# A change to a kernel

A Trainium2 kernel in Tile for eight cores. Each change is traced through the code before it is run; then its result is given, and at the end why.

## The inputs

From the reference program:

~~~python
D_MODEL = 1024
BATCH = 1
SEQ = 512
DEPTH = 1
NSA_WIDTH = D_MODEL // 2
POOL_WIDTH = D_MODEL // 4
SGU_WIDTH = D_MODEL // 4
MIX_WIDTH = NSA_WIDTH + POOL_WIDTH + SGU_WIDTH
NSA_HEADS = 8
NSA_KV_GROUPS = 2
HEADS_PER_GROUP = NSA_HEADS // NSA_KV_GROUPS
HEAD_DIM = NSA_WIDTH // NSA_HEADS
KV_WIDTH = NSA_KV_GROUPS * HEAD_DIM
GATE_WIDTH = NSA_HEADS * 3
CMP_STRIDE = 16
CMP_LEN = 2 * CMP_STRIDE
CMP_HIDDEN = 2 * HEAD_DIM
SEL_BLOCK = 64
SEL_TOPK = 16
N_LOCAL_SEL = 2
SEL_RATIO = SEL_BLOCK // CMP_STRIDE
SEL_AGG = (1.0, 2.0, 2.0, 2.0, 1.0)
FORCE_SCORE = 1e9
WINDOW = 512
Q_BLOCK = 128
REL_BUCKETS = 32
REL_MAX_DIST = 1024
POOL_WINDOWS = (2, 4, 8, 16)
POOL_GROUPS = len(POOL_WINDOWS)
POOL_CH = POOL_WIDTH // POOL_GROUPS
SGU_GROUPS = 4
SGU_CH = SGU_WIDTH // SGU_GROUPS
SGU_CHUNK = 128
IN_WIDTHS = (NSA_WIDTH, KV_WIDTH, KV_WIDTH, KV_WIDTH, KV_WIDTH, KV_WIDTH, KV_WIDTH,
             GATE_WIDTH, POOL_WIDTH, SGU_WIDTH, SGU_WIDTH)
MEM_LEN = 256
def setup_float32(seed: int = 0) -> dict:
    key = jax.random.key(0)
    ks = iter(jax.random.split(key, 40))
    def nrm(shape, scale):
        return jax.random.normal(next(ks), shape, F32) * scale
    def gain(shape):
        return 1.0 + 0.1 * jax.random.normal(next(ks), shape, F32)
    L, D, H2 = DEPTH, D_MODEL, 2 * FFN_HIDDEN
    return {
        'x': nrm((BATCH, SEQ, D), 1.0),
        'mem': nrm((BATCH, MEM_LEN, D), 1.0),
        'rel_bias': nrm((REL_BUCKETS, NSA_HEADS), 0.2),
        'mix_norm_pre': gain((L, D)),
        'mix_norm_post': gain((L, D)),
        'w_in': nrm((L, D, IN_WIDTH), D ** -0.5),
        'cmp_pos': nrm((L, 2, CMP_LEN, HEAD_DIM), 0.1),
        'cmp_w1': nrm((L, 2, CMP_LEN, HEAD_DIM, CMP_HIDDEN), (CMP_LEN * HEAD_DIM) ** -0.5),
        'cmp_b1': nrm((L, 2, CMP_HIDDEN), 0.01),
        'cmp_w2': nrm((L, 2, CMP_HIDDEN, HEAD_DIM), CMP_HIDDEN ** -0.5),
        'cmp_b2': nrm((L, 2, HEAD_DIM), 0.01),
        'pool_w': nrm((L, POOL_GROUPS, POOL_CH, POOL_CH), POOL_CH ** -0.5),
        'pool_scale': gain((L, POOL_WIDTH)),
        'sgu_norm_g': gain((L, SGU_WIDTH)),
        'sgu_norm_b': nrm((L, SGU_WIDTH), 0.01),
        'sgu_w': nrm((L, SGU_GROUPS, SGU_CHUNK, SGU_CHUNK), SGU_CHUNK ** -0.5),
        'sgu_b': gain((L, SGU_GROUPS, SGU_CHUNK)),
        'w_out': nrm((L, MIX_WIDTH, D), MIX_WIDTH ** -0.5),
        'mem_norm_pre': gain((L, D)),
        'mem_norm_kv': gain((L, D)),
        'mem_norm_post': gain((L, D)),
        'w_mq': nrm((L, D, D), D ** -0.5),
        'w_mk': nrm((L, D, D), D ** -0.5),
        'w_mv': nrm((L, D, D), D ** -0.5),
        'w_mo': nrm((L, D, D), D ** -0.5),
        'ffn_norm_pre': gain((L, D)),
        'ffn_norm_post': gain((L, D)),
        'w_up': nrm((L, D, H2), D ** -0.5),
        'conv_w': nrm((L, CONV_WIDTH, H2), CONV_WIDTH ** -0.5),
        'conv_b': nrm((L, H2), 0.01),
        'w_down': nrm((L, FFN_HIDDEN, D), FFN_HIDDEN ** -0.5),
    }
def setup_float32(seed=0):
    import zlib
    import numpy as np
    out = dict(_drawn_inputs(seed))
    spreads = {}
    factors = {'cmp_b1': 23.272, 'cmp_b2': 8.0, 'sgu_norm_b': 8.0, 'conv_b': 8.0}
    for name, (base, spread) in spreads.items():
        noise = np.random.default_rng([zlib.crc32(name.encode()), seed]).standard_normal(out[name].shape)
        drawn = base * np.exp(spread * noise) if base else spread * noise
        out[name] = __import__('jax').numpy.asarray(drawn.astype(out[name].dtype))
    for name, factor in factors.items():
        out[name] = (out[name] * factor).astype(out[name].dtype)
    return out
def setup_inputs():
    return {k: jnp.asarray(v).astype(jnp.bfloat16) for k, v in setup_float32(0).items()}
~~~

## The kernel

This version passes the check below. Parts that the changes do not touch are left out, as marked.

~~~python
import numpy as np
import ml_dtypes
from concourse import mybir
import concourse.bass as bass
F32 = mybir.dt.float32
BF = mybir.dt.bfloat16
AF = mybir.ActivationFunctionType
ALU = mybir.AluOpType
AX = mybir.AxisListType
GROUPS = [list(range(8))]
NEG = -1.0e30
EPS = 1e-6
WINS = (2, 4, 8, 16)
ORDER = (
    "pc S31 kvc S32 R31 R32 Z2 HK X31 sr X32 sx dw xw1 bx xw0 S21 g1 gw0 S22 S11 S12 g2 V0 R12 g3 V1 gw1 "
    "vs0 V2 g4 vs1 V3 vs2 R21 kc R22 S01 kv S02 R11 vs3 Z1 sc R01 cT ge W0 X21 R02 ge1 cX C3 X22 T31 cC "
    "T30 X12 X11 W1 C2 X01 X02 C1 E30 C0 T20 gl T10 E31 T21 T00 E21 tc E00 P30 P31 pb P21 P00 ws pd wT "
    "E20 bn E10 dT ms ln Z5 P10 tE vn P20 mr oP po pm oE pe xo mS xT md y0 mp0 mp1 mg0 mp2 mg1 mp3 mg3 "
    "mg2 Z1 y1 kk q1 u1 n1 kA kq r1 vx ks u2 "
).split()
def input_shard_spec():
    c = ("core_a", "core_b", "hbm")
    return {
        "rel_bias": (None, c),
        "w_mk": (None, None, c),
        "w_mv": (None, None, c),
    }
def _bf(a):
    return np.ascontiguousarray(a.astype(np.float32)).astype(ml_dtypes.bfloat16)
def _bucket(d):
    if d < 16:
        return d
    th = [16, 21, 27, 35, 46, 59, 77, 99, 128, 166, 216, 280, 363, 470]
    return 16 + sum(d >= t for t in th) - 1
# ... lines 35 to 70 left out
def kernel(tc, ins, outs):
# ... lines 72 to 78 left out
    scratch = nc.dram_tensor("revscr", [128, 640], BF)
    ET = mybir.EngineType
    est = contextlib.ExitStack()
    with tc.sbuf_pool(name="sb", bufs=1) as sb, \
            tc.tile_pool(name="ps", bufs=8, space=bass.MemoryType.PSUM) as psp, \
            tc.manual_schedule(engines={ET.PE, ET.Activation, ET.DVE, ET.SP, ET.Pool}):
        eb = est.enter_context(tc.sbuf_pool(name="eb", bufs=1))
        def bank(name):
            return psp.tile([128, 512], F32, tag="b", name=name)
        mm = nc.tensor.matmul
        act = nc.scalar.activation
        V = nc.vector
        G = nc.gpsimd
        paced = []
        def load(out, in_, depth=0):
            inst = nc.sync.dma_start(out=out, in_=in_)
            if depth and len(paced) >= depth:
                tc.add_manual_dep(inst.ins, paced[-depth].ins.name,
                                  mybir.DependencyInfo(mybir.DependencyClass.Sync, mybir.DependencyReason.DATA), reason="paced loads")
            if depth:
                paced.append(inst)
            return inst
        nc.scalar.preload_act_table_set("natural_log_exp_and_others")
        pid = nc.sync.partition_id()
        g = pid // 4
        par = (pid % 2) * 64
        win = ins["w_in"][0]
        x = ins["x"][0]
        ca = sb.tile([128, 128], BF, name="ca")
        ident = ca[:]
        cb = sb.tile([128, 384], BF, name="cb")
        pairs = cb[:, 0:128]
        esel = cb[0:4, 128:384]
        veca = sb.tile([8, 128], BF, name="veca")
        vec = sb.tile([128, 128], BF, name="vec")
        xt01 = eb.tile([128, 2, 1024], BF, tag="xs", name="xt01")
        xt = [xt01[:, i, :] for i in range(2)] + [eb.tile([128, 1024], BF, name=f"xt{i}") for i in range(2, 4)]
        wA = eb.tile([128, 8, 4, 64], BF, name="wA")
        wV = eb.tile([128, 8, 131], BF, name="wV")
        wQ = eb.tile([128, 8, 64], BF, name="wQ")
        w1 = eb.tile([128, 32, 128], BF, name="w1")
        rb0 = sb.tile([33, 1], BF, name="rb0")
        oh = eb.tile([33, 640], BF, name="oh")
        vm = sb.tile([128, 4], F32, name="vm")
        pos = sb.tile([32, 2, 64], BF, name="pos")
        w2 = sb.tile([128, 2, 64], BF, name="w2")
        b2v = sb.tile([1, 64], BF, name="b2v")
        xw = eb.tile([128, 1024], BF, name="xw")
        tab = eb.tile([128, 320], BF, name="tab")
        wP = eb.tile([128, 8, 768], BF, name="wP")
        mt = eb.tile([128, 2, 1024], BF, name="mt")
        wmk = eb.tile([128, 8, 128], BF, name="wmk")
        wmv = eb.tile([128, 8, 128], BF, name="wmv")
        wsl = eb.tile([64, 4, 128], BF, name="wsl")
        bs = sb.tile([4, 64], BF, name="bs")
        pw = sb.tile([128, 2, 64], BF, name="pw")
        sgb = eb.tile([128, 2, 256], BF, name="sgb")
        wos = sb.tile([128, 4, 1024], BF, name="wos")
        won = sb.tile([128, 4, 1024], BF, name="won")
        wmq = sb.tile([128, 8, 1024], BF, name="wmq", tag="wmq")
        wmo = sb.tile([128, 8, 1024], BF, name="wmo")
        cv = sb.tile([8, 352], BF, name="cv")
        gfin = sb.tile([128, 512], BF, name="gfin")
        mkall = sb.tile([128, 8, 256], BF, name="mkall")
        mvall = sb.tile([128, 8, 256], BF, name="mvall")
        oall = sb.tile([128, 8, 64], BF, name="oall")
        h3all = [sb.tile([128, 8, 4, 64], BF, name=f"h3all{h}") for h in range(2)]
        actall = [sb.tile([128 if j < 2 else 96, 8, 64], BF, name=f"actall{j}") for j in range(3)]
        fin = [sb.tile([128, 8, 256], BF, name=f"fin{j}") for j in range(2)]
# ... lines 148 to 154 left out
        def kvcols(j):
            return win[:, bass.ds(g * 64 + (512 + j * 128), 64)].rearrange("(k p) d -> p k d", p=128)
        G.memset(vec[:], 0.0)
        for n, nm in enumerate(["mix_norm_pre", "mix_norm_post", "mem_norm_pre", "mem_norm_kv", "mem_norm_post", "ffn_norm_pre"]):
            if n and n != 3:
                G.dma_start(out=vec[n * 8:(n + 1) * 8, :], in_=ins[nm][0].rearrange("(k p) -> k p", p=128))
        gkv = sb.tile([128, 8], BF, name="gkv")
        G.dma_start(out=gkv[:], in_=ins["mem_norm_kv"][0].rearrange("(p k) -> p k", k=8))
        G.dma_start(out=vec[48:50, :], in_=ins["pool_scale"][0].rearrange("(k p) -> k p", p=128))
        G.dma_start(out=vec[50:52, :], in_=ins["cmp_b1"][0])
        G.dma_start(out=vec[52:53, 0:64], in_=ins["cmp_b2"][0, 0:1, :])
        G.dma_start(out=pos[:], in_=ins["cmp_pos"][0].rearrange("a l d -> l a d"))
        G.dma_start(out=w2[:], in_=ins["cmp_w2"][0].rearrange("a h d -> h a d"))
        G.dma_start(out=b2v[:], in_=ins["cmp_b2"][0, 1:2, :])
        G.dma_start(out=vm[:], in_=d_vm[:, :])
        def loads_b():
            load(wQ[:], win[:, bass.ds(pid * 64, 64)].rearrange("(k p) d -> p k d", p=128))
            load(wA[:, :, 0, :], kvcols(0))
            load(wA[:, :, 1, :], kvcols(1))
            load(xw[64:128, :], x[bass.ds(pid * 64, 64), :], 4)
            load(xw[0:64, :], x[bass.ds(((pid + 7) % 8) * 64, 64), :], 4)
            for h in range(2):
                for a in range(2):
                    load(w1[a * 64:(a + 1) * 64, h * 16:(h + 1) * 16, :], ins["cmp_w1"][0, a, h * 16:(h + 1) * 16].rearrange("l d h -> d l h"), 4)
            for n, j in enumerate([3, 5]):
                load(wV[:, :, n * 64:(n + 1) * 64], kvcols(j))
            load(wV[:, :, 128:131], win[:, bass.ds(pid * 3 + 1280, 3)].rearrange("(k p) d -> p k d", p=128))
            for t in range(2):
                load(mt[:, t, :], ins["mem"][0][t * 128:(t + 1) * 128, :], 4)
            for h in range(4):
                load(wP[:, h * 2:(h + 1) * 2, :], win[h * 256:(h + 1) * 256, 1304:2072].rearrange("(k p) d -> p k d", p=128), 4)
            load(tab[:], d_tab[bass.ds(pid * 128, 128), :])
            load(wmk[:], ins["w_mk"][0].rearrange("(p k) d -> p k d", p=128), 4)
            load(wmv[:], ins["w_mv"][0].rearrange("(p k) d -> p k d", p=128), 4)
            sguw = ins["sgu_w"][0].rearrange("h t s -> t h s")
            load(wsl[:, :, 0:64], sguw[bass.ds(par, 64), :, 0:64])
            load(wsl[:, :, 64:128], sguw[bass.ds(par, 64), :, bass.ds(par, 64)])
            load(bs[:], ins["sgu_b"][0][:, bass.ds(par, 64)])
            for half in range(2):
                load(cv[half * 4:half * 4 + 3, :], ins["conv_w"][0][:, bass.ds(pid * 352 + half * 2816, 352)])
                load(cv[half * 4 + 3:half * 4 + 4, :], ins["conv_b"][:, bass.ds(pid * 352 + half * 2816, 352)])
            wout = ins["w_out"][0]
            for q in range(4):
                load(wos[:, q:q + 1, :], wout[512 + q * 128:512 + (q + 1) * 128, :].rearrange("(k p) n -> p k n", p=128), 4)
            for q in range(4):
                load(won[:, q:q + 1, :], wout[q * 128:(q + 1) * 128, :].rearrange("(k p) n -> p k n", p=128), 4)
            for q in range(8):
                load(wmq[:, q:q + 1, :], ins["w_mq"][0][q * 128:(q + 1) * 128, :].rearrange("(k p) n -> p k n", p=128), 4)
            for q in range(8):
                load(wmo[:, q:q + 1, :], ins["w_mo"][0][q * 128:(q + 1) * 128, :].rearrange("(k p) n -> p k n", p=128), 4)
        ones = sb.tile([128, 128], BF, name="ones")
        V.memset(ones[:], 1.0)
        warm = sb.tile([128, 512], BF, name="warm")
        V.memset(warm[:], 0.0)
        wb = bank("wb")
        def spin(n, cols=512, src=None):
            lw = warm[:, 0:128] if src is None else src
            for _ in range(n):
                mm(wb[:, 0:cols], lhsT=lw, rhs=warm[:, 0:cols], start=True, stop=True)
        epst = sb.tile([128, 2], F32, name="epst")
        V.memset(epst[:, 0:1], EPS)
        V.memset(epst[:, 1:2], -2.772588722239781)
        rbx = eb.tile([33, 128], BF, name="rbx")
        V.memset(rbx[32:33, :], NEG)
        P0 = sb.tile([128, 4, 32], BF, name="P0")
        V.memset(P0[:], 0.0)
        def bc(v, n):
            return v.unsqueeze(2).to_broadcast([128, v.shape[1], n])
        ss = sb.tile([128, 8], F32, name="ss")
        lnt = sb.tile([128, 8], F32, name="lnt")
        rs = sb.tile([128, 8], F32, name="rs")
        gm = sb.tile([128, 8], F32, name="gm")
        def sumsq(src, i, on_act):
            junk = eb.tile([128, 1024], BF, tag=f"junk{int(on_act)}", name="junk")
            if on_act:
                act(junk[:], src, AF.Square, accum_out=ss[:, i:i + 1])
            else:
                V.tensor_tensor_reduce(junk[:], src, src, 1.0, 0.0, ALU.mult, ALU.add, ss[:, i:i + 1])
        def rstd(i, j):
            act(lnt[:, i:j], ss[:, i:j], AF.Ln, scale=1.0 / 1024, bias=epst[:, 0:1])
            act(rs[:, i:j], lnt[:, i:j], AF.Exp, scale=-0.5)
        def rdiag(i):
            dg = sb.tile([128, 128], BF, name=f"dg{i}")
            V.tensor_scalar(dg[:], ident, scalar1=rs[:, i:i + 1], scalar2=None, op0=ALU.mult)
            return dg
        spin(5)
        V.tensor_copy(rbx[0:32, :], rb0[0:32, :].to_broadcast([32, 128]))
        r1 = bank("r1")
        mm(r1[:], lhsT=rbx[:], rhs=oh[:, 0:512], start=True, stop=True)
        r2 = bank("r2")
        mm(r2[:, 0:128], lhsT=rbx[:], rhs=oh[:, 512:640], start=True, stop=True)
# ... lines 246 to 248 left out
        rev = eb.tile([128, 640], BF, name="rev")
        act(rev[:, 0:512], r1[:], AF.Copy)
        act(rev[:, 512:640], r2[:, 0:128], AF.Copy)
        load(scratch[:, :], rev[:])
        load(wA[:, :, 2, :], kvcols(2))
        load(wA[:, :, 3, :], kvcols(4))
        T = sb.tile([128, 512], BF, name="T")
        sk = scratch[:, :]
        load(T[:], bass.AP(sk.tensor, 127, [[639, 128], [1, 512]]))
        loads_b()
        def fold(t, w):
            G.tensor_tensor(t, t, gm[:, 4:8].unsqueeze(2).to_broadcast([128, 4, w]), op=ALU.mult)
        sqq = sb.tile([128, 3, 64], F32, name="sqq")
        def sumsq_pool(src, i):
            sqp = eb.tile([128, 1024], F32, tag="xs", name="sqp")
            G.tensor_tensor(sqp[:], src, src, op=ALU.mult)
            for w in (512, 256, 128, 64):
                dst = sqq[:, i - 4, :] if w == 64 else sqp[:, 0:w]
                G.tensor_tensor(dst, sqp[:, 0:w], sqp[:, w:2 * w], op=ALU.add)
        fold(wA[:, 4:8, 2, :], 64)
        G.dma_start(out=cb[:], in_=d_ca[:, 128:512])
        fold(wA[:, 4:8, 3, :], 64)
        G.dma_start(out=pw[0:64, :, :], in_=ins["pool_w"][0].rearrange("(q a) c d -> a c q d", a=2)[0])
        fold(wQ[:, 4:8, :], 64)
        G.dma_start(out=pw[64:128, :, :], in_=ins["pool_w"][0].rearrange("(q a) c d -> a c q d", a=2)[1])
        G.dma_start(out=sgb[:, 0, :], in_=ins["sgu_norm_g"][0:1, :].to_broadcast([128, 256]))
        fold(wA[:, 4:8, 0, :], 64)
        G.dma_start(out=sgb[:, 1, :], in_=ins["sgu_norm_b"][0:1, :].to_broadcast([128, 256]))
# ... lines 277 to 284 left out
        gx = eb.tile([128, 8, 512], BF, name="gx")
        pk = bank("pk")
        pq = bank("pq")
        def proj_kq(h):
            ts = slice(h * 256, (h + 1) * 256)
            for k in range(8):
                mm(pk[:, ts], lhsT=wA[:, k, 2:4, :].rearrange("p a d -> p (a d)"), rhs=gx[:, k, ts], start=(k == 0 and h == 0), stop=(k == 7), skip_group_check=True)
        def proj_q(h):
            ts = slice(h * 256, (h + 1) * 256)
            for k in range(8):
                for a in range(2):
                    mm(pq[a * 64:(a + 1) * 64, ts], lhsT=wQ[:, k, :], rhs=gx[:, k, ts], start=(k == 0 and h == 0), stop=(k == 7), skip_group_check=True)
        for i in range(4):
            ti = slice(i * 128, (i + 1) * 128)
            for h in range(2):
                xp = bank("xp")
                for k in range(4):
                    kk = h * 4 + k
                    mm(xp[:, k * 128:(k + 1) * 128], lhsT=xt[i][:, kk * 128:(kk + 1) * 128], rhs=ident, start=(k == 0), stop=(k == 3), skip_group_check=True)
                if h == 0:
                    V.tensor_tensor(gx[:, 0:4, ti], xp[:].rearrange("p (k t) -> p k t", k=4), bc(gm[:, 0:4], 128), op=ALU.mult)
# ... lines 306 to 311 left out
        junk3 = eb.tile([128, 512], BF, name="junk3")
        junk4 = eb.tile([128, 512], BF, name="junk4")
        V.tensor_tensor_reduce(junk3[:], xt[3][:, 0:512], xt[3][:, 0:512], 1.0, 0.0, ALU.mult, ALU.add, ss[:, 3:4])
        act(junk4[:], xt[3][:, 512:1024], AF.Square, accum_out=ss[:, 7:8])
        V.tensor_tensor(ss[:, 3:4], ss[:, 3:4], ss[:, 7:8], op=ALU.add)
        spin(3)
        proj_kq(0)
# ... lines 319 to 325 left out
        vT = sb.tile([128, 64], F32, name="vT")
        G_POST, G_MEM, G_KV, G_MPOST, G_FFN = [vT[:, n * 8:(n + 1) * 8] for n in range(1, 6)]
        posT = sb.tile([128, 32], BF, name="posT")
        V.tensor_copy(vT[:], pvv[:, 0:64])
        V.tensor_copy(posT[:], pp[:, 0:32])
        gkvf = sb.tile([128, 8], F32, name="gkvf")
        V.tensor_copy(gkvf[:], gkv[:])
        G_KV = gkvf[:]
# ... lines 334 to 338 left out
        rbc = eb.tile([128, 512], F32, name="rbc")
        act(rbc[:], rbp[:], AF.Copy)
        kT = sb.tile([128, 512], BF, name="kT")
        qT = sb.tile([128, 512], BF, name="qT")
        V.tensor_mul(kT[:], pk[:], rbc[:])
        V.scalar_tensor_tensor(qT[:], pq[:], 0.125, rbc[:], op0=ALU.mult, op1=ALU.mult)
        vsb = sb.tile([128, 4, 2, 2, 64], BF, name="vsb")
        gsb = sb.tile([128, 4, 3], F32, name="gsb")
        ge = sb.tile([128, 4, 3], F32, name="ge")
        ge1 = sb.tile([128, 4, 3], F32, name="ge1")
        mxs = sb.tile([128, 4, 3], F32, name="mxs")
        sms = sb.tile([128, 4, 3], F32, name="sms")
        cfs = sb.tile([128, 4, 3], F32, name="cfs")
        rcs = sb.tile([128, 4, 3], F32, name="rcs")
        kvc = eb.tile([128, 512], BF, name="kvc")
        b1 = sb.tile([128, 2], F32, name="b1")
        xh = sb.tile([128, 62], F32, name="xh")
        gt = sb.tile([128, 62], F32, name="gt")
        gh = sb.tile([128, 62], BF, name="gh")
        kcT = sb.tile([64, 31], BF, name="kcT")
        vc = sb.tile([31, 2, 64], BF, name="vc")
        sxc = sb.tile([128, 4, 32], F32, name="sxc")
        osb = sb.tile([128, 512], BF, name="osb")
        gw = eb.tile([128, 8, 128], BF, name="gw")
        psb = sb.tile([128, 256], BF, name="psb")
        vg = sb.tile([128, 256], BF, name="vg")
        ug = sb.tile([128, 128], BF, name="ug")
        bst = sb.tile([128, 6], F32, name="bst")
        bmv = sb.tile([128, 2], F32, name="bmv")
        lnv = sb.tile([128, 2], F32, name="lnv")
        mixT = sb.tile([128, 4, 64], BF, name="mixT")
        dT = sb.tile([128, 2, 64], BF, name="dT")
        wsT = sb.tile([128, 4, 64], BF, name="wsT")
        vn = [sb.tile([128, 256], BF, name=f"vn{e}") for e in range(3)]
        xT = sb.tile([128, 8, 64], BF, name="xT")
        xTg = sb.tile([128, 8, 64], BF, name="xTg")
        mg = eb.tile([128, 8, 256], BF, name="mg")
        kvs = [sb.tile([128, 256], BF, name=f"kvs{e}") for e in range(2)]
        B = {}
        D = {}
        U = {}
        def unit(name):
            def reg(fn):
                U[name] = fn
                return fn
            return reg
        def values(i):
            pv = B[f"pv{i}"] = bank("pv")
            for k in range(8):
                mm(pv[:, 0:131], lhsT=gx[:, k, i * 128:(i + 1) * 128], rhs=wV[:, k, :], start=(k == 0), stop=(k == 7))
        def values_out(i):
            pv = B[f"pv{i}"]
            act(vsb[:, i, :, :, :], pv[:, 0:128].rearrange("p (a d) -> p a d", a=2).unsqueeze(2).to_broadcast([128, 2, 2, 64]), AF.Copy, scale=rs[:, i:i + 1])
            act(gsb[:, i, :], pv[:, 128:131], AF.Copy, scale=rs[:, i:i + 1])
        def score(i, b):
            nk = 128 * (i + 1)
            s = slice((b - 1) * 64, b * 64)
            sp = B[f"sp{i}{b}"] = bank("sp")
            mm(sp[:, 0:nk], lhsT=qT[s, i * 128:(i + 1) * 128], rhs=kT[s, 0:nk], start=True, stop=True)
        def score_bias(i, b):
            nk = 128 * (i + 1)
            sx = D[f"sx{i}{b}"] = eb.tile([128, nk], F32, name=f"sx{i}{b}")
            V.tensor_tensor_reduce(sx[:], B[f"sp{i}{b}"][:, 0:nk], T[:, 384 - 128 * i:512], -1.0, 3.0e38, ALU.add, ALU.min, mxs[:, i, b:b + 1])
        def score_exp(i, b):
            nk = 128 * (i + 1)
            P = D[f"P{i}{b}"] = eb.tile([128, nk], BF, name=f"P{i}{b}")
            act(P[:], D[f"sx{i}{b}"][:], AF.Exp, scale=-1.0, bias=mxs[:, i, b:b + 1], accum_out=sms[:, i, b:b + 1])
        def coef(i):
            V.scalar_tensor_tensor(cfs[:, i, 1:3], sms[:, i, 1:3], 1.0, ge1[:, i, 1:3], op0=ALU.max, op1=ALU.mult)
            V.reciprocal(rcs[:, i, 1:3], cfs[:, i, 1:3])
            for b in (1, 2):
                dg = D[f"dg{i}{b}"] = eb.tile([128, 128], BF, name=f"adg{i}{b}")
                V.tensor_scalar(dg[:], ident, scalar1=rcs[:, i, b:b + 1], scalar2=None, op0=ALU.mult)
        def blocks(i, c):
            return [(b, j) for b in (1, 2) for j in range(i + 1)][c * 4:c * 4 + 4]
        def ptrans(i, c):
            ch = blocks(i, c)
            tp = B[f"tp{i}{c}"] = bank("tp")
            for n, (b, j) in enumerate(ch):
                mm(tp[:, n * 128:(n + 1) * 128], lhsT=D[f"P{i}{b}"][:, j * 128:(j + 1) * 128], rhs=D[f"dg{i}{b}"][:], start=(n == 0), stop=(n == len(ch) - 1), skip_group_check=True)
        def pevac(i, c):
            w = len(blocks(i, c)) * 128
            pt = D[f"pt{i}{c}"] = eb.tile([128, w], BF, name=f"pt{i}{c}")
            if c == 1 or i == 0:
                V.tensor_copy(pt[:], B[f"tp{i}{c}"][:, 0:w])
            else:
                act(pt[:], B[f"tp{i}{c}"][:, 0:w], AF.Copy)
        def pvmm(lhsT, rhs, i, last=False):
            st = "op" not in B
            if st:
                B["op"] = bank("op")
            mm(B["op"][:, i * 128:(i + 1) * 128], lhsT=lhsT, rhs=rhs, start=st, stop=last, skip_group_check=True)
        def pval(i, c):
            for n, (b, j) in enumerate(blocks(i, c)):
                pvmm(vsb[:, j, b - 1, :, :].rearrange("p a d -> p (a d)"), D[f"pt{i}{c}"][:, n * 128:(n + 1) * 128], i)
# ... lines 434 to 446 left out
        U["ge1"] = lambda: V.tensor_scalar(ge1[:], ge[:], scalar1=1.0, scalar2=None, op0=ALU.add)
        @unit("pc")
        def _():
            pc = B["pc"] = bank("pc")
            for k in range(8):
                mm(pc[:], lhsT=wA[:, k, 0:2, :].rearrange("p a d -> p (a d)"), rhs=gx[:, k, :], start=(k == 0), stop=(k == 7))
        U["kvc"] = lambda: V.tensor_mul(kvc[:], B["pc"][:], rbc[:])
        @unit("HK")
        def _():
            hh = B["hh"] = (bank("hk"), bank("hv"))
            for l in range(32):
                for a in range(2):
                    s = slice(a * 64, a * 64 + 64)
                    mm(hh[a][:, 0:31], lhsT=w1[s, l, :], rhs=kvc[s, l:l + 481:16], start=(l == 0), stop=False, skip_group_check=True)
                for a in range(2):
                    s = slice(a * 64, a * 64 + 64)
                    mm(hh[a][:, 31:32], lhsT=w1[s, l, :], rhs=posT[s, l:l + 1], start=False, stop=(l == 31), skip_group_check=True)
        @unit("bx")
        def _():
            hh = B["hh"]
            for a in range(2):
                V.tensor_add(b1[:, a:a + 1], hh[a][:, 31:32], vT[:, 50 + a:51 + a])
                V.tensor_scalar(xh[:, a * 31:(a + 1) * 31], hh[a][:, 0:31], scalar1=b1[:, a:a + 1], scalar2=None, op0=ALU.add)
        U["g1"] = lambda: act(gt[:], xh[:], AF.Square)
        @unit("g2")
        def _():
            V.tensor_scalar(gt[:], gt[:], scalar1=0.044715, scalar2=1.0, op0=ALU.mult, op1=ALU.add)
            V.tensor_tensor(gt[:], gt[:], xh[:], op=ALU.mult)
        U["g3"] = lambda: act(gt[:], gt[:], AF.Exp, scale=-1.5957691216057308)
        @unit("g4")
        def _():
            V.tensor_scalar(gt[:], gt[:], scalar1=1.0, scalar2=None, op0=ALU.add)
            V.reciprocal(gt[:], gt[:])
            V.tensor_tensor(gh[:], gt[:], xh[:], op=ALU.mult)
        @unit("kc")
        def _():
            pkc = B["pkc"] = bank("pkc")
            mm(pkc[0:64, 0:31], lhsT=w2[:, 0, :], rhs=gh[:, 0:31], start=True, stop=True)
            pvc = B["pvc"] = bank("pvc")
            mm(pvc[0:31, 0:64], lhsT=gh[:, 31:62], rhs=w2[:, 1, :], start=True, stop=False)
            mm(pvc[0:31, 0:64], lhsT=ones[0:1, 0:31], rhs=b2v[:], start=False, stop=True)
        @unit("kv")
        def _():
            act(kcT[:], B["pkc"][0:64, 0:31], AF.Identity, bias=vT[0:64, 52:53])
            act(vc[:], B["pvc"][0:31, 0:64].unsqueeze(1).to_broadcast([31, 2, 64]), AF.Copy)
        @unit("sc")
        def _():
            spc = B["spc"] = bank("spc")
            for i in range(4):
                mm(spc[:, i * 32:i * 32 + 31], lhsT=qT[0:64, i * 128:(i + 1) * 128], rhs=kcT[:], start=(i == 0), stop=(i == 3), skip_group_check=True)
        @unit("cT")
        def _():
            for i in range(4):
                nn = 8 * i + 7
                j0 = 384 - 128 * i + 31
                V.tensor_tensor_reduce(sxc[:, i, 0:nn], B["spc"][:, i * 32:i * 32 + nn], T[:, j0:j0 + 16 * (nn - 1) + 1:16], -1.0, 3.0e38, ALU.add, ALU.min, mxs[:, i, 0:1])
        @unit("cX")
        def _():
            for i in range(4):
                nn = 8 * i + 7
                act(P0[:, i, 0:nn], sxc[:, i, 0:nn], AF.Exp, scale=-1.0, bias=mxs[:, i, 0:1], accum_out=sms[:, i, 0:1])
        @unit("cC")
        def _():
            V.scalar_tensor_tensor(cfs[:, :, 0:1], sms[:, :, 0:1], 1.0, ge1[:, :, 0:1], op0=ALU.max, op1=ALU.mult)
            V.reciprocal(rcs[:, :, 0:1], cfs[:, :, 0:1])
            V.tensor_mul(rcs[:, 0, 0:1], rcs[:, 0, 0:1], vm[:, 0:1])
            for i in range(4):
                dg = D[f"cdg{i}"] = eb.tile([128, 128], BF, name=f"cdg{i}")
                V.tensor_scalar(dg[:], ident, scalar1=rcs[:, i, 0:1], scalar2=None, op0=ALU.mult)
        @unit("tc")
        def _():
            tpc = B["tpc"] = bank("tpc")
            for i in range(4):
                mm(tpc[0:31, i * 128:(i + 1) * 128], lhsT=P0[:, i, 0:31], rhs=D[f"cdg{i}"][:], start=(i == 0), stop=(i == 3), skip_group_check=True)
        @unit("tE")
        def _():
            ptc = D["ptc"] = eb.tile([31, 512], BF, name="ptc")
            act(ptc[:], B["tpc"][0:31, :], AF.Copy)
        @unit("oP")
        def _():
            for i in range(4):
                pvmm(vc[:].rearrange("p a d -> p (a d)"), D["ptc"][:, i * 128:(i + 1) * 128], i, last=True)
        U["sr"] = lambda: V.tensor_reduce(ss[:, 4:5], sqq[:, 0, :], axis=AX.X, op=ALU.add)
        U["ms"] = lambda: V.tensor_reduce(ss[:, 5:7], sqq[:, 1:3, :], axis=AX.X, op=ALU.add)
        @unit("sx")
        def _():
            rstd(4, 5)
        @unit("dw")
        def _():
            D["dgw"] = rdiag(4)
        def xwt(hf):
            xwp = B[f"xwp{hf}"] = bank("xwp")
            for k in range(4):
                mm(xwp[:, k * 128:(k + 1) * 128], lhsT=xw[:, (hf * 4 + k) * 128:(hf * 4 + k + 1) * 128], rhs=D["dgw"][:], start=(k == 0), stop=(k == 3))
        def gwt(hf):
            V.tensor_tensor(gw[:, hf * 4:(hf + 1) * 4, :], B[f"xwp{hf}"][:].rearrange("p (k t) -> p k t", k=4), bc(gm[:, hf * 4:(hf + 1) * 4], 128), op=ALU.mult)
        def wproj(k0, k1):
            if k0 == 0:
                B["pvw"] = bank("pvw")
                B["pu"] = bank("pu")
            pvw, pu = B["pvw"], B["pu"]
            for k in range(k0, k1):
                mm(pvw[:, 0:256], lhsT=gw[:, k, :], rhs=wP[:, k, 0:256], start=(k == 0), stop=False, skip_group_check=True)
                mm(pvw[:, 256:512], lhsT=gw[:, k, :], rhs=wP[:, k, 512:768], start=False, stop=(k == 7), skip_group_check=True)
                for m in range(2):
                    mm(pu[:, m * 64:(m + 1) * 64], lhsT=wP[:, k, 256 + m * 128:256 + (m + 1) * 128], rhs=gw[:, k, 64:128],
                       start=(k == 0 and m == 0), stop=(k == 7 and m == 1), skip_group_check=True)
        for h in range(2):
            U[f"xw{h}"] = lambda h=h: xwt(h)
            U[f"gw{h}"] = lambda h=h: gwt(h)
            U[f"W{h}"] = lambda h=h: wproj(h * 4, h * 4 + 4)
        @unit("gl")
        def _():
            nc.scalar.preload_act_table_set("gelu_apprx_tanh_and_others")
            act(vg[:], B["pvw"][:, 256:512], AF.Gelu_apprx_tanh)
            act(ug[:], B["pu"][:, 0:128], AF.Gelu_apprx_tanh)
            nc.scalar.preload_act_table_set("natural_log_exp_and_others")
        U["pb"] = lambda: V.tensor_copy(psb[:], B["pvw"][:, 0:256])
        @unit("bn")
        def _():
            V.bn_stats(bst[:], vg[:])
            V.bn_aggr(bmv[:], bst[:])
        @unit("ln")
        def _():
            act(lnv[:, 0:1], bmv[:, 1:2], AF.Ln, bias=epst[:, 0:1])
            act(lnv[:, 1:2], lnv[:, 0:1], AF.Exp, scale=-0.5)
        @unit("pd")
        def _():
            pd = B["pd"] = bank("pd")
            for gi in range(4):
                a = gi % 2
                mm(pd[a * 64:(a + 1) * 64, (gi // 2) * 64:(gi // 2 + 1) * 64], lhsT=psb[:, gi * 64:(gi + 1) * 64], rhs=tab[:, gi * 64:(gi + 1) * 64],
                   start=(gi < 2), stop=(gi >= 2), skip_group_check=True)
        U["dT"] = lambda: V.tensor_copy(dT[:].rearrange("p m t -> p (m t)"), B["pd"][:, 0:128])
        @unit("po")
        def _():
            po = B["po"] = [bank("po0"), bank("po1")]
            for gi in range(4):
                a, q = gi % 2, gi // 2
                s = slice(a * 64, a * 64 + 64)
                mm(po[a][s, q * 64:(q + 1) * 64], lhsT=pw[s, q, :], rhs=dT[s, q, :], start=(q == 0), stop=(q == 1), skip_group_check=True)
        @unit("pe")
        def _():
            for gi in range(4):
                a, q = gi % 2, gi // 2
                s = slice(a * 64, a * 64 + 64)
                act(mixT[s, q, :], B["po"][a][s, q * 64:(q + 1) * 64], AF.Copy, scale=vT[s, 48 + q:49 + q])
        @unit("ws")
        def _():
            pws = B["pws"] = bank("pws")
            for h in range(4):
                mm(pws[:, h * 64:(h + 1) * 64], lhsT=wsl[:, h, :], rhs=ca[0:64, 0:64], start=(h == 0), stop=(h == 3))
        U["wT"] = lambda: V.tensor_tensor(wsT[:], B["pws"][:, 0:256].rearrange("p (h t) -> p h t", h=4), tab[:, 256:320].unsqueeze(1).to_broadcast([128, 4, 64]), op=ALU.mult)
        @unit("vn")
        def _():
            V.tensor_scalar(vn[0][:], vg[:], scalar1=bmv[:, 0:1], scalar2=lnv[:, 1:2], op0=ALU.subtract, op1=ALU.mult)
            V.tensor_tensor(vn[1][:], vn[0][:], sgb[:, 0, :], op=ALU.mult)
            V.tensor_tensor(vn[2][:], vn[1][:], sgb[:, 1, :], op=ALU.add)
        @unit("pm")
        def _():
            pm = B["pm"] = bank("pm")
            for q in range(2):
                mm(pm[:, q * 64:(q + 1) * 64], lhsT=esel[:, q * 128:(q + 1) * 128], rhs=bs[:], start=(q == 0), stop=False, skip_group_check=True)
            for h in range(4):
                a, q = h % 2, h // 2
                mm(pm[a * 64:(a + 1) * 64, q * 64:(q + 1) * 64], lhsT=vn[2][:, h * 64:(h + 1) * 64], rhs=wsT[:, h, :], start=False, stop=True, skip_group_check=True)
        U["mS"] = lambda: V.tensor_tensor(mixT[:, 2:4, :].rearrange("p m t -> p (m t)"), B["pm"][:, 0:128], ug[:], op=ALU.mult)
        @unit("xo")
        def _():
            xop = B["xop"] = bank("xop")
            for k in range(8):
                mm(xop[:, k * 64:(k + 1) * 64], lhsT=xw[64:128, k * 128:(k + 1) * 128], rhs=ca[64:128, 64:128], start=(k == 0), stop=(k == 7))
        @unit("xT")
        def _():
            act(xT[:].rearrange("p k t -> p (k t)"), B["xop"][:], AF.Copy)
            G.tensor_tensor(xTg[:], xT[:], bc(G_MEM, 64), op=ALU.mult)
        U["mr"] = lambda: rstd(5, 7)
        @unit("md")
        def _():
            D["mdg"] = [rdiag(5), rdiag(6)]
        def mtrans(q):
            mp = B[f"mp{q}"] = bank("mp")
            for kk in range(2):
                for t in range(2):
                    k = q * 2 + kk
                    mm(mp[:, kk * 256 + t * 128:kk * 256 + (t + 1) * 128], lhsT=mt[:, t, k:1024:8], rhs=D["mdg"][t][:],
                       start=(kk == 0 and t == 0), stop=(kk == 1 and t == 1), skip_group_check=True)
        def mevac(q):
            mp = B[f"mp{q}"]
            if q % 2 == 0:
                V.tensor_tensor(mg[:, q * 2:(q + 1) * 2, :], mp[:].rearrange("p (k t) -> p k t", k=2), bc(G_KV[:, q * 2:(q + 1) * 2], 256), op=ALU.mult)
            else:
                for kk in range(2):
                    act(mg[:, q * 2 + kk, :], mp[:, kk * 256:(kk + 1) * 256], AF.Copy, scale=G_KV[:, q * 2 + kk:q * 2 + kk + 1])
        for q in range(4):
            U[f"mp{q}"] = lambda q=q: mtrans(q)
            U[f"mg{q}"] = lambda q=q: mevac(q)
        @unit("kk")
        def _():
            pkv = B["pkv"] = bank("pkv")
            for k in range(8):
                mm(pkv[:, 0:256], lhsT=wmk[:, k, :], rhs=mg[:, k, :], start=(k == 0), stop=(k == 7))
        @unit("kq")
        def _():
            pv = B["pmv"] = bank("pmv")
            for t in range(2):
                for k in range(8):
                    mm(pv[:, t * 128:(t + 1) * 128], lhsT=mg[:, k, t * 128:(t + 1) * 128], rhs=wmv[:, k, :], start=(t == 0 and k == 0), stop=(k == 7), skip_group_check=True)
        with tc.collective(replica_groups=GROUPS, shared_outs=[t[:] for t in rx], sems=10) as cc:
            sem = list(cc.sems)
            @unit("oE")
            def _():
                V.tensor_copy(osb[:], B["op"][:])
                cc.remote_dma_broadcast_einops(oall[:], osb[:], remote_sem=sem[1], rearrange="R p (S f) -> S p R f")
            @unit("ks")
            def _():
                act(kvs[1][:], B["pmv"][:, 0:256], AF.Copy)
                cc.remote_dma_broadcast_einops(mvall[:], kvs[1][:], remote_sem=sem[9], repeat="R p f -> S p R f")
            @unit("kA")
            def _():
                act(kvs[0][:], B["pkv"][:, 0:256], AF.Copy)
                cc.remote_dma_broadcast_einops(mkall[:], kvs[0][:], remote_sem=sem[0], repeat="R p f -> S p R f")
            @unit("y0")
            def _():
                yp = B["yp"] = bank("yp")
                for k in range(4):
                    for m in range(8):
                        mm(yp[:, m * 64:(m + 1) * 64], lhsT=wos[:, k, m * 128:(m + 1) * 128], rhs=mixT[:, k, :], start=(k == 0 and m == 0), stop=False, skip_group_check=True)
            @unit("y1")
            def _():
                cc.wait_inc(sem[1], 16, acquire=[oall[:]])
                omx = sb.tile([128, 4, 64], BF, name="omx")
                for a in range(2):
                    s = slice(a * 64, a * 64 + 64)
                    V.tensor_copy(omx[s, :, :], oall[s, a::2, :])
                for r in range(4):
                    for m in range(8):
                        mm(B["yp"][:, m * 64:(m + 1) * 64], lhsT=won[:, r, m * 128:(m + 1) * 128], rhs=omx[:, r, :], start=False, stop=(r == 3 and m == 7), skip_group_check=True)
            res1 = {}
            for nm in ("u1", "u2", "v1", "x1g"):
                res1[nm] = sb.tile([128, 8, 64], BF, name=nm)
            u1, u2, v1, x1g = [res1[nm] for nm in ("u1", "u2", "v1", "x1g")]
            sq1 = sb.tile([128, 512], BF, name="sq1")
            n1l = sb.tile([128, 64], F32, name="n1l")
            r1t = sb.tile([128, 64], BF, name="r1t")
            gpg = sb.tile([128, 8], F32, name="gpg")
            def yv():
                return B["yp"][:].rearrange("p (k t) -> p k t", k=8)
            U["q1"] = lambda: act(sq1[:], B["yp"][:], AF.Square)
            @unit("n1")
            def _():
                sp = B["n1"] = bank("n1")
                for m in range(8):
                    mm(sp[:, 0:64], lhsT=ones[:], rhs=sq1[:, m * 64:(m + 1) * 64], start=(m == 0), stop=(m == 7))
            @unit("r1")
            def _():
                act(n1l[:], B["n1"][:, 0:64], AF.Ln, scale=1.0 / 1024, bias=epst[:, 0:1])
                act(r1t[:], n1l[:], AF.Exp, scale=-0.5)
            U["u1"] = lambda: V.tensor_tensor(u1[:], yv(), bc(gpg[:], 64), op=ALU.mult)
            U["u2"] = lambda: V.tensor_tensor(u2[:], yv(), bc(G_POST, 64), op=ALU.mult)
            @unit("vx")
            def _():
                for h in range(2):
                    hs = slice(h * 4, h * 4 + 4)
                    V.tensor_tensor(v1[:, hs, :], u1[:, hs, :], r1t[:].unsqueeze(1).to_broadcast([128, 4, 64]), op=ALU.mult)
                    V.tensor_tensor(x1g[:, hs, :], v1[:, hs, :], xTg[:, hs, :], op=ALU.add)
            V.tensor_mul(gpg[:], G_POST, G_MEM)
            for name in ORDER:
# ... lines 715 to 719 left out
            late = est.enter_context(tc.tile_pool(name="late", bufs=1, reuse_waits="tile"))
            wup = late.tile([128, 8, 2, 352], BF, name="wup")
            for q in range(4):
                for half in range(2):
                    load(wup[:, q * 2:(q + 1) * 2, half, :], ins["w_up"][0][q * 256:(q + 1) * 256, bass.ds(pid * 352 + half * 2816, 352)].rearrange("(k p) n -> p k n", p=128), 4)
            wd = [late.tile([128, 8, 1024], BF, name=f"wd{j}") for j in range(2)] + [sb.tile([96, 8, 1024], BF, name="wd2", tag="wmq")]
            def load_wd(j, r0, r1, after=None):
                n = 128 if j < 2 else 96
                src = ins["w_down"][0].rearrange("(r q) n -> q r n", q=352)
                for r in range(r0, r1):
                    inst = load(wd[j][:, r:r + 1, :], src[j * 128:j * 128 + n, r:r + 1, :], 4 if j < 2 else 5)
                    if after is not None and r == r0:
                        tc.add_manual_dep(inst.ins, after.ins.name,
                                          mybir.DependencyInfo(mybir.DependencyClass.Sync, mybir.DependencyReason.DATA), reason="behind the gather")
            load_wd(0, 0, 3)
            def fbc(r, n=8):
                return r.unsqueeze(1).to_broadcast([128, n, 64])
            def v3(t):
                return t.rearrange("p (k t) -> p k t", k=8)
            def res(name):
                return late.tile([128, 8, 64], BF, name=name)
# ... lines 741 to 744 left out
            gsq = sb.tile([128, 8], F32, name="gsq")
            V.tensor_mul(gsq[:], G_MPOST, G_MPOST)
            gfm = sb.tile([128, 8], F32, name="gfm")
            V.tensor_mul(gfm[:], G_MPOST, G_FFN)
            gq2 = late.tile([128, 8, 128], BF, name="gq2")
# ... lines 750 to 752 left out
            sq2 = late.tile([128, 512], BF, name="sq2")
# ... lines 754 to 756 left out
            def qproj(q, k0, k1):
                for k in range(k0, k1):
                    for m in range(4):
                        mm(qps[q][:, m * 64:(m + 1) * 64], lhsT=wmq[:, k, (q * 4 + m) * 128:(q * 4 + m + 1) * 128], rhs=x1g[:, k, :],
                           start=(k == 0 and m == 0), stop=(k == 7 and m == 3), skip_group_check=True)
            qm = [late.tile([128, 4, 64], BF, name=f"qm{q}") for q in range(2)]
            mxm = late.tile([128, 2], F32, name="mxm")
            nbm = late.tile([128, 2], F32, name="nbm")
            pmm = late.tile([128, 2, 256], BF, name="pmm")
            smm = late.tile([128, 2], F32, name="smm")
            rcm = late.tile([128, 2], F32, name="rcm")
            r2l = late.tile([128, 2], F32, name="r2l")
            sxx = late.tile([128, 64], F32, name="sxx")
            sps = []
            def mscores(q):
                sp2 = bank(f"sp2{q}")
                sps.append(sp2)
                for kk in range(2):
                    for a in range(2):
                        mm(sp2[a * 64:(a + 1) * 64, 0:256], lhsT=qm[q][:, a * 2 + kk, :], rhs=mkall[:, q * 4 + a * 2 + kk, :],
                           start=(kk == 0), stop=(kk == 1), skip_group_check=True)
# ... lines 778 to 802 left out
            pT = [late.tile([128, 2, 128], BF, name=f"pT{q}") for q in range(2)]
            for q in range(2):
                V.reciprocal(rcm[:, q:q + 1], smm[:, q:q + 1])
                dg = late.tile([128, 128], BF, name=f"mdgq{q}")
# ... lines 807 to 815 left out
            om = [late.tile([128, 4, 64], BF, name=f"om{q}") for q in range(2)]
# ... lines 817 to 835 left out
            sq3 = late.tile([128, 512], BF, name="sq3")
# ... lines 837 to 841 left out
            r3l = late.tile([128, 64], F32, name="r3l")
            r3t = late.tile([128, 64], BF, name="r3t")
            act(r3l[:], syp[:, 0:64], AF.Ln, scale=1.0 / 1024, bias=epst[:, 0:1])
            act(r3t[:], r3l[:], AF.Exp, scale=-0.5)
            suu = bank("suu")
            for m in range(8):
# ... lines 848 to 858 left out
            t4 = late.tile([128, 3, 64], F32, name="t4")
            V.tensor_tensor(t4[:, 0, :], suu[:, 0:64], r3t[:], op=ALU.mult)
            V.scalar_tensor_tensor(t4[:, 1, :], sxu[:, 0:64], 2.0, t4[:, 0, :], op0=ALU.mult, op1=ALU.add)
            V.tensor_tensor(t4[:, 2, :], t4[:, 1, :], r3t[:], op=ALU.mult)
            V.tensor_tensor(t4[:, 0, :], t4[:, 2, :], sxx[:], op=ALU.add)
            V.tensor_scalar(t4[:, 1, :], t4[:, 0, :], scalar1=0.0, scalar2=None, op0=ALU.max)
            r4l = late.tile([128, 64], F32, name="r4l")
            r4t = late.tile([128, 64], BF, name="r4t")
            act(r4l[:], t4[:, 1, :], AF.Ln, scale=1.0 / 1024, bias=epst[:, 0:1])
            act(r4t[:], r4l[:], AF.Exp, scale=-0.5)
            nc.scalar.preload_act_table_set("gelu_apprx_tanh_and_others")
            w3g = res("w3g")
            V.tensor_tensor(w3g[:], u3g[:], fbc(r3t[:]), op=ALU.mult)
            x2g = res("x2g")
            V.tensor_tensor(x2g[:], w3g[:], x1gf[:], op=ALU.add)
            h3 = [late.tile([128, 4, 64], BF, name=f"h3_{h}") for h in range(2)]
            for h in range(2):
# ... lines 876 to 882 left out
            x2 = res("x2")
            V.tensor_tensor(x2[:], w3[:], x1[:], op=ALU.add)
            spin(5, src=x2g[:, 0:2, :].rearrange("p k t -> p (k t)"))
            for h in range(2):
# ... lines 887 to 891 left out
            x2r = late.tile([128, 512], F32, name="x2r")
            act(x2r[:], xrp[:], AF.Copy)
            cvp = bank("cvp")
            for j in range(3):
                n = 128 if j < 2 else 96
                mm(cvp[0:n, j * 8:(j + 1) * 8], lhsT=cv[:, j * 128:j * 128 + n], rhs=ca[0:8, 0:8], start=(j == 0), stop=(j == 2), skip_group_check=True)
            cvT = sb.tile([128, 24], F32, name="cvT")
            V.tensor_copy(cvT[:, 0:16], cvp[:, 0:16])
            V.tensor_copy(cvT[0:96, 16:24], cvp[0:96, 16:24])
            spin(1)
            aps = {}
            for j in range(3):
                for half in range(2):
                    aps[(j, half)] = bank(f"up{j}{half}")
            order = [(0, 0, 0), (0, 1, 0), (0, 0, 1), (0, 1, 1)] + [(j, half, h) for j in (1, 2) for half in range(2) for h in range(2)]
            for (j, half, h) in order:
                n = 128 if j < 2 else 96
                for kk in range(4):
                    k = h * 4 + kk
                    mm(aps[(j, half)][0:n, :].rearrange("p (r t) -> p r t", r=8), lhsT=wup[:, k, half, j * 128:j * 128 + n], rhs=h3all[h][:, :, kk, :],
                              start=(k == 0), stop=(k == 7))
            dp = bank("dp")
            def conv(j):
                n = 128 if j < 2 else 96
                rr = []
                gg = late.tile([128, 512], BF, tag="gg", name="gg", bufs=2)
                for half in range(2):
                    ap = aps[(j, half)]
                    w = [cvT[0:n, j * 8 + half * 4 + e:j * 8 + half * 4 + e + 1] for e in range(4)]
                    s0 = late.tile([128, 512], F32, tag=f"s0{half}", name="s0", bufs=2)
                    act(s0[0:n, :], ap[0:n, :], AF.Identity, scale=w[2], bias=w[3])
                    V.scalar_tensor_tensor(s0[0:n, 1:512], ap[0:n, 0:511], w[1], s0[0:n, 1:512], op0=ALU.mult, op1=ALU.add)
                    s1 = late.tile([128, 512], BF, tag=f"s1{half}", name="s1", bufs=2)
                    V.scalar_tensor_tensor(s1[0:n, 2:512], ap[0:n, 0:510], w[0], s0[0:n, 2:512], op0=ALU.mult, op1=ALU.add)
                    G.tensor_copy(s1[0:n, 0:2], s0[0:n, 0:2])
                    rr.append(s1)
                act(gg[0:n, :], rr[0][0:n, :], AF.Gelu_apprx_tanh)
                t = late.tile([n, 512], BF, name=f"act{j}")
                V.tensor_tensor(t[:], gg[0:n, :], rr[1][0:n, :], op=ALU.mult)
                cc.remote_dma_broadcast_einops(actall[j][:], t[:], remote_sem=sem[4 + j], rearrange="R p (S f) -> S p R f")
            def down(j):
                cc.wait_inc(sem[4 + j], 16, acquire=[actall[j][:]])
                for r in range(8):
                    for a in range(2):
                        mm(dp[a * 64:(a + 1) * 64, :], lhsT=actall[j][:, r, :], rhs=wd[j][:, r, a * 512:(a + 1) * 512],
                           start=(j == 0 and r == 0), stop=(j == 2 and r == 7), skip_group_check=True)
            for j in range(3):
                conv(j)
            nc.scalar.preload_act_table_set("natural_log_exp_and_others")
            for j in range(3):
                down(j)
            pairf = sb.tile([128, 128], F32, name="pairf")
            V.tensor_copy(pairf[:], pairs)
            ssd = sb.tile([128, 4], F32, name="ssd")
            uf = late.tile([128, 512], F32, name="uf")
            sqd = late.tile([128, 512], BF, tag="sq", name="sqd", bufs=2)
# ... lines 948 to 951 left out
            lf = sb.tile([128, 2], F32, name="lf")
            act(lf[:, 0:1], psm[:, 0:1], AF.Ln, scale=1.0 / 1024, bias=epst[:, 0:1])
            act(lf[:, 1:2], lf[:, 0:1], AF.Exp, scale=-0.5)
            for q in range(2):
                cs = slice(q * 256, (q + 1) * 256)
                x3 = sb.tile([128, 256], BF, name=f"x3{q}")
                V.scalar_tensor_tensor(x3[:], uf[:, cs], lf[:, 1:2], x2r[:, cs], op0=ALU.mult, op1=ALU.add)
                cc.remote_dma_broadcast_einops(fin[q][:], x3[:], remote_sem=sem[7 + q], repeat="R p f -> S p R f")
            for q in range(2):
# ... lines 961 to 967 left out
~~~

## The check

Each version is built for the chip and then run in the instruction-level simulator with its race detector on. The run must end, and the outputs must be finite and agree with the reference within bounds. A version can fail by a data race, a semaphore race, a deadlock, NaN or inf, wrong values, a read of memory that it has not written, or a refusal by the build. The simulator fills memory that was never written with NaN and refuses most reads of bytes that still belong to an earlier tile. Tile gives a tile its slot at its first write; tiles of one tag take their slots in the order in which the code first writes them, while other ready work may be reordered; a deadlock over slots is found when the kernel is built. The race detector takes semaphore waits and drains, with what follows from them, as order. Queue order serves between TensorE's matmuls and transposes, except in the row-tile case below; on another engine it does not order a compute instruction's write after an earlier compute instruction's read, whatever the distance. It also counts as data races, when nothing orders them, two engines on one PSUM bank and 32-partition quadrant, reads included; two matmuls from different row tiles of one tiling mode into one bank and quadrant; and two Pool instructions in which different Q7 cores both read or both write the same 16 partitions, the cores being counted from each operand's start partition. A wait on an engine's compute instruction covers its earlier compute instructions. Most reads of SBUF or PSUM bytes last written under another tensor's name are refused, padding included.

## Change 1, to the kernel above

~~~diff
--- before.py
+++ after.py
@@ -16,7 +16,7 @@
     "vs0 V2 g4 vs1 V3 vs2 R21 kc R22 S01 kv S02 R11 vs3 Z1 sc R01 cT ge W0 X21 R02 ge1 cX C3 X22 T31 cC "
     "T30 X12 X11 W1 C2 X01 X02 C1 E30 C0 T20 gl T10 E31 T21 T00 E21 tc E00 P30 P31 pb P21 P00 ws pd wT "
     "E20 bn E10 dT ms ln Z5 P10 tE vn P20 mr oP po pm oE pe xo mS xT md y0 mp0 mp1 mg0 mp2 mg1 mp3 mg3 "
-    "mg2 Z1 y1 kk q1 u1 n1 kA kq r1 vx ks u2 "
+    "mg2 Z1 y1 kk gz q1 u1 n1 kA kq r1 vx ks u2 "
 ).split()
 def input_shard_spec():
     c = ("core_a", "core_b", "hbm")
@@ -190,9 +190,8 @@
             load(wsl[:, :, 0:64], sguw[bass.ds(par, 64), :, 0:64])
             load(wsl[:, :, 64:128], sguw[bass.ds(par, 64), :, bass.ds(par, 64)])
             load(bs[:], ins["sgu_b"][0][:, bass.ds(par, 64)])
-            for half in range(2):
-                load(cv[half * 4:half * 4 + 3, :], ins["conv_w"][0][:, bass.ds(pid * 352 + half * 2816, 352)])
-                load(cv[half * 4 + 3:half * 4 + 4, :], ins["conv_b"][:, bass.ds(pid * 352 + half * 2816, 352)])
+            load(cv[0:6, :], ins["conv_w"][0].rearrange("e (h c) -> h e c", h=2)[:, :, bass.ds(pid * 352, 352)])
+            load(cv[6:8, :], ins["conv_b"][0].rearrange("(h c) -> h c", h=2)[:, bass.ds(pid * 352, 352)])
             wout = ins["w_out"][0]
             for q in range(4):
                 load(wos[:, q:q + 1, :], wout[512 + q * 128:512 + (q + 1) * 128, :].rearrange("(k p) n -> p k n", p=128), 4)
@@ -560,7 +559,7 @@
             nc.scalar.preload_act_table_set("gelu_apprx_tanh_and_others")
             act(vg[:], B["pvw"][:, 256:512], AF.Gelu_apprx_tanh)
             act(ug[:], B["pu"][:, 0:128], AF.Gelu_apprx_tanh)
-            nc.scalar.preload_act_table_set("natural_log_exp_and_others")
+        U["gz"] = lambda: nc.scalar.preload_act_table_set("natural_log_exp_and_others")
         U["pb"] = lambda: V.tensor_copy(psb[:], B["pvw"][:, 0:256])
         @unit("bn")
         def _():
@@ -568,8 +567,7 @@
             V.bn_aggr(bmv[:], bst[:])
         @unit("ln")
         def _():
-            act(lnv[:, 0:1], bmv[:, 1:2], AF.Ln, bias=epst[:, 0:1])
-            act(lnv[:, 1:2], lnv[:, 0:1], AF.Exp, scale=-0.5)
+            G.tensor_scalar(lnv[:, 1:2], bmv[:, 1:2], scalar1=EPS, scalar2=-0.5, op0=ALU.add, op1=ALU.pow)
         @unit("pd")
         def _():
             pd = B["pd"] = bank("pd")
@@ -620,7 +618,10 @@
         def _():
             act(xT[:].rearrange("p k t -> p (k t)"), B["xop"][:], AF.Copy)
             G.tensor_tensor(xTg[:], xT[:], bc(G_MEM, 64), op=ALU.mult)
-        U["mr"] = lambda: rstd(5, 7)
+        @unit("mr")
+        def _():
+            G.tensor_scalar(lnt[:, 5:7], ss[:, 5:7], scalar1=1.0 / 1024, scalar2=EPS, op0=ALU.mult, op1=ALU.add)
+            G.tensor_scalar(rs[:, 5:7], lnt[:, 5:7], scalar1=-0.5, scalar2=None, op0=ALU.pow)
         @unit("md")
         def _():
             D["mdg"] = [rdiag(5), rdiag(6)]
@@ -917,7 +918,7 @@
                 gg = late.tile([128, 512], BF, tag="gg", name="gg", bufs=2)
                 for half in range(2):
                     ap = aps[(j, half)]
-                    w = [cvT[0:n, j * 8 + half * 4 + e:j * 8 + half * 4 + e + 1] for e in range(4)]
+                    w = [cvT[0:n, j * 8 + e:j * 8 + e + 1] for e in (half * 3, half * 3 + 1, half * 3 + 2, 6 + half)]
                     s0 = late.tile([128, 512], F32, tag=f"s0{half}", name="s0", bufs=2)
                     act(s0[0:n, :], ap[0:n, :], AF.Identity, scale=w[2], bias=w[3])
                     V.scalar_tensor_tensor(s0[0:n, 1:512], ap[0:n, 0:511], w[1], s0[0:n, 1:512], op0=ALU.mult, op1=ALU.add)
~~~

### Trace

1. Hunks, in order.
 - `ORDER` gains `gz` between `kk` and `q1`.
 - `loads_b`: four loads into `cv` [8, 352] become two, to rows 0:6 and 6:8.
 - `gl` loses its closing table preload; `U["gz"]` issues it.
 - `ln`: two ScalarE calls become one Pool `tensor_scalar` writing `lnv[:, 1:2]`.
 - `mr`: `rstd(5, 7)` becomes two Pool `tensor_scalar` through `lnt[:, 5:7]` to `rs[:, 5:7]`.
 - `conv`: the column indices into `cvT` change. No bank, tag or semaphore index changes.

2. `ORDER`. `U["gz"]` is registered beside `gl`, before `for name in ORDER:`, so the name resolves. It touches no tile.

3. `cv` shapes. The old code put `conv_w[0][:, ...]` into three rows, so the conv width is 3 and `conv_w[0]` is [3, 5632], with half size 2816. `"e (h c) -> h e c"` with h=2 gives [2, 3, 2816], and the slice `pid * 352` of 352 gives [2, 3, 352]. Core 0 starts at 0, core 3 at 1056, core 7 at 2464 and ends at 2816, inside the half. Strides: h steps 2816, e steps 5632, c steps 1. The old start for half 1 was pid*352+2816: the same element.

4. Does the write land properly, with `cv[0:6, :]` two-dimensional [6, 352] and a source of [2, 3, 352]? Both hold 2112 elements. Walked in order, the source gives (h0,e0), (h0,e1), (h0,e2), (h1,e0), (h1,e1), (h1,e2), which fill rows 0 to 5. The SBUF side steps partitions in dim 0 only, so the Trainium skill's warning in its DMA page, against later SBUF dims that step partitions, is not met; the split dims are on the DRAM side. That page also chooses the engine count by dividing the slowest dims of both sides, here 2 and 6, so k = 2, and it reports DMAs whose two sides were split differently. This shows that the engines take unlike dims. Whether `dma_start` itself compares the ranks is not shown; that stays a residual risk of refusal.

5. Bias. `conv_b[0]` is [5632]; `"(h c) -> h c"` gives [2, 2816], and the slice [2, 352] matches `cv[6:8, :]`. Row 6 is half 0, row 7 half 1. Rows 0..7 are all written before `mm(cvp[0:n, ...], lhsT=cv[:, ...], rhs=ca[0:8, 0:8])` reads eight partitions. Both loads have depth 0, so `paced` keeps its members and no paced dependency shifts.

6. Readers of the rows. The matmul with the identity puts row e of `cv` into column j*8+e. The new list for half 0 is columns 0, 1, 2, 6; for half 1 it is 3, 4, 5, 7. Then `w[0]`, `w[1]`, `w[2]` are taps 0, 1, 2 and `w[3]` the bias, in the same roles as before. At j=0, half 0: 0,1,2,6. At j=1, half 0: 8,9,10,14. At j=2, half 1: 19,20,21,23; `cvT` has 24 columns and its rows 0:96 of 16:24 are copied. A permutation error between loads and use is therefore excluded; the remaining `cv` reader in print is this matmul.

7. The preload. Between `gl` and `gz`, does any ScalarE work need Exp or Ln? `X31` to `X01`, `X02` and `cX` all precede `gl`, as do `g3` and `ge`. After `gl`: `pevac` copies, `tE` Copy, `pe` Copy with scale, `xT` Copy, `mg1` and `mg3` Copy. The old `ln` and `mr` were the Ln and Exp users there, and both are gone from ScalarE. The ScalarE page of the Trainium skill puts copy in every set as filler, so these run under the gelu set. Lines 434 to 446, holding some registrations, are left out; the score helpers printed above them fix the kinds that `X`, `E` and `T` suggest.

8. After `gz`: `q1` is Square, `kA` Copy, `r1` Ln then Exp, `ks` Copy. `gz` stands before `r1` in the order, on an engine that the skill calls strict FIFO. The set is right for `r1`.

9. `ln` on Pool. `bmv[:, 1:2]` is written by `bn_aggr` in `bn`, which precedes `ln`; it is SBUF, F32, so Pool may read it. The value is (var + 1e-6) to the power -0.5, which equals exp(-0.5·ln(var+EPS)). The base is positive, so no NaN. `vn` reads `lnv[:, 1:2]`; column 0 is now never written, but the printed reader takes only column 1. The cross-engine edges V to Pool to V are tile dependencies and receive semaphores.

10. `mr` on Pool. `ms` writes `ss[:, 5:7]` on VectorE earlier in `ORDER`. First instruction: ss/1024 + EPS into `lnt[:, 5:7]`; second: power -0.5 into `rs[:, 5:7]`. Old form: exp(-0.5·ln(ss/1024+EPS)). Equal. `md` reads `rs[:, 5:6]` and `rs[:, 6:7]` through `rdiag`.

11. Do the two Pool instructions race over `lnt`? The GPSIMD page warns that a Pool instruction may read stale bytes where a different core wrote. Both operands start at partition 0 and span 128, so core k writes and reads partitions 16k to 16k+15 of its own. Same-core read-after-write, besides a tracked tile dependency. Pool neighbours are the earlier `fold`, `sumsq_pool` and DMA work, then `xTg`; they also start at partition 0 and touch other bytes.

12. Waiting order. VectorE at `vn` needs Pool's `ln`, which needs `bn`, earlier on VectorE. VectorE at `md` needs `mr`, which needs `ms`, earlier on VectorE. `xTg` comes after `mr` on Pool and needs ScalarE's `xT`; ScalarE's `xT` needs TensorE's `xo`, which needs `xw` and `ca`. No edge points backward, so no cycle.

13. Is `ALU.pow` legal on Pool? The Trainium skill does not list ALU operations per engine. The operands are SBUF fp32 with immediate scalars, so no stated rule is broken; support for the operation is a residual risk like the rank in step 4.

14. Weighing. No order, value or initialisation fault follows from the printed lines. The riskiest new access is the load into `cv[0:6, :]` from a three-dimensional source; its row order is closed by `(half * 3, half * 3 + 1, half * 3 + 2, 6 + half)`. The forecast is a pass; should it fail, a refusal over that load's shapes or over Pool's `pow` would be met first, at the build.

Verdict before the run: it passes the check (chance of passing: 80 in 100).

### Result

The version was refused by the build.

~~~text
AssertionError: tensor_scalar on nc.gpsimd: op0=add and op1=pow must each be one of bypass, add, subtract, mult, max, min, is_equal, is_gt, is_ge, is_le, is_lt, the Pool engine's TENSOR_SCALAR op set (neuron-cc: NCC_IXCG966 "Instruction engine check failed (Pool)"; a bit-vector op pair is a Vector-engine-only form there, NCC_IBIR766). not_equal and the bit-vector ops run on nc.vector.tensor_scalar; divide, pow, mod and abs_max on neither engine's tensor_scalar
~~~

## Trying a fix

Step 13 left Pool's support for `pow` open. The message closes it: with `op0=add and op1=pow` it names the new call in `ln`, where `scalar1=EPS` is added and -0.5 is the power. The second call in `mr`, `op0=ALU.pow` into `rs[:, 5:7]`, is the same slip. VectorE is no way out, since neither engine's `tensor_scalar` takes `pow` or `divide`. To keep the change, a repair should supply 1/sqrt(v) without ScalarE's Ln and Exp, because `gz` now restores their table set only after `kk` and using them before it would cost further table switches. Mult and add are in Pool's set, and `V.reciprocal` is used elsewhere. Newton's step y(1.5 - 0.5vy²), started at 2/(1+v), which never exceeds 1/sqrt(v), serves both places. `ss[:, 5:7]` and `bst[:, 0:1]` are spent by then and serve as scratch.

~~~diff
--- before.py
+++ after.py
@@ -566,7 +566,16 @@
             V.bn_stats(bst[:], vg[:])
             V.bn_aggr(bmv[:], bst[:])
+        def newton_rsqrt(y, v, t):
+            V.tensor_scalar(t, v, scalar1=0.5, scalar2=0.5, op0=ALU.mult, op1=ALU.add)
+            V.reciprocal(y, t)
+            for _ in range(5):
+                G.tensor_tensor(t, y, y, op=ALU.mult)
+                G.tensor_tensor(t, t, v, op=ALU.mult)
+                G.tensor_scalar(t, t, scalar1=-0.5, scalar2=1.5, op0=ALU.mult, op1=ALU.add)
+                G.tensor_tensor(y, y, t, op=ALU.mult)
         @unit("ln")
         def _():
-            G.tensor_scalar(lnv[:, 1:2], bmv[:, 1:2], scalar1=EPS, scalar2=-0.5, op0=ALU.add, op1=ALU.pow)
+            G.tensor_scalar(lnv[:, 0:1], bmv[:, 1:2], scalar1=1.0, scalar2=EPS, op0=ALU.mult, op1=ALU.add)
+            newton_rsqrt(lnv[:, 1:2], lnv[:, 0:1], bst[:, 0:1])
         @unit("pd")
         def _():
@@ -622,5 +631,5 @@
         def _():
             G.tensor_scalar(lnt[:, 5:7], ss[:, 5:7], scalar1=1.0 / 1024, scalar2=EPS, op0=ALU.mult, op1=ALU.add)
-            G.tensor_scalar(rs[:, 5:7], lnt[:, 5:7], scalar1=-0.5, scalar2=None, op0=ALU.pow)
+            newton_rsqrt(rs[:, 5:7], lnt[:, 5:7], ss[:, 5:7])
         @unit("md")
         def _():
~~~

Only mult and add remain in Pool's `tensor_scalar`, and no tile is added. The mean square in `mr` lies near 1 and the variance in `ln` near 0.35, where five steps reach fp32 rounding; even at 0.05 the error is about 4e-5. Every operand starts at partition 0, and both engines wait only on earlier work. The `cv` loads were issued before `ln` was traced, so their shapes were accepted there. Left-out lines and later build checks remain the risk. Chance of passing: 83 in 100.

The patched version passed the check.

The run confirms that the build accepts the Newton form and that its values stay in bounds on these inputs; the patched version was not run on a chip. The patch cures the fault for the check and keeps the change. The Newton form is an approximation, and its error after five steps grows as the variance or the mean square moves far from 1. That `ss[:, 5:7]` and `bst[:, 0:1]` are "spent by then" is likely, as it rests partly on left-out lines. No other printed call uses `pow`.

## Why change 1 failed

The rule comes from the message: the build holds each op of a `tensor_scalar` against the set that the issuing engine offers for that instruction form. Before the change these roots were Ln and Exp calls on ScalarE, and the printed Pool calls used only multiply, add, copy and memset, so the rule was met. The first new call in `mr`, a multiply and an add, is legal.

On a chip. The build refuses this version, so no program exists and nothing reaches a chip.

The trace in hindsight. Step 13 went wrong. It asked "Is `ALU.pow` legal on Pool?" and closed on the absence of a listed rule: "so no stated rule is broken". SBUF fp32 operands and immediate scalars settle the memory side, not whether the engine's `tensor_scalar` takes that op. Step 14 named the refusal again, yet left it behind a forecast of a pass.

The printed code gave a warning sign, though not the rule. Every inverse root in the printed lines before the change is an Ln and Exp pair on ScalarE, as in `rstd`, and no printed line there uses `pow`. A new op on a new engine had no support from the code and deserved more than a remark.

Steps 9 and 10 checked the algebra and the edges but took the instruction's existence for granted.

The doubt in step 4 about unlike ranks in the `cv` load was unfounded as to the check: the patched version keeps both loads and passed. The support that step 4 gave was false, though. In the DMA page the DMAs whose sides were split differently are among the runs past the descriptor limit, which timed out, so they do not show that "the engines take unlike dims".

Step 11's "they also start at partition 0" does not hold for the Pool DMAs, such as the one into `pw[64:128, :, :]`; the refusal did not turn on it.

To carry over. When a change moves arithmetic to another engine, check each `op0` and `op1` against that engine's own op set for that instruction form. `pow` is refused in a `tensor_scalar` on Pool and on VectorE alike; an inverse root moved there can be built from instructions that these engines accept, as the patch does with multiply, add and `V.reciprocal`.
